# A change to a kernel

A Trainium2 kernel in Tile. Each change is traced through the code before it is run; then its result is given, and at the end why.

## The inputs

From the reference program:

~~~python
D_MODEL = 1024
BATCH = 1
SEQ = 256
DEPTH = 1
EPS = 1e-6
NEG = -1e30
SGU_WIDTH = 1024
SGU_GROUPS = 8
SGU_GROUP_DIM = SGU_WIDTH // SGU_GROUPS
CHUNK = 128
ATT_HEADS = 8
ATT_HEAD_DIM = 128
ATT_WIDTH = ATT_HEADS * ATT_HEAD_DIM
MOBA_BLOCK = 256
MOBA_TOPK = 3
Q_BLOCK = 64
NUM_BUCKETS = 32
MAX_DISTANCE = 128
IN_WIDTH = 2 * SGU_WIDTH + 3 * ATT_WIDTH
N_BRANCH = 2
MEM_LEN = 256
X_HEADS = 4
X_HEAD_DIM = 128
X_WIDTH = X_HEADS * X_HEAD_DIM
N_GROUPS = 8
EXPERTS_PER_GROUP = 8
N_EXPERTS = N_GROUPS * EXPERTS_PER_GROUP
TOP_K_EXPERTS = 2
EXPERT_HIDDEN = 512
MOE_BLOCK = 256
kernel_name = 'hybrid_sgu_moba_hmoe_block'
_drawn_inputs = setup_inputs
def setup_inputs(seed: int = 0) -> dict:
    key = jax.random.key(seed)
    ks = jax.random.split(key, 32)
    f32 = jnp.float32
    L = DEPTH
    D = D_MODEL
    def nrm(k, shape, scale):
        return jax.random.normal(k, shape, f32) * scale
    return {
        'x': nrm(ks[0], (BATCH, SEQ, D), 1.0),
        'mem': nrm(ks[1], (BATCH, MEM_LEN, D), 1.0),
        'norm_mix': 1.0 + nrm(ks[2], (L, D), 0.1),
        'w_in': nrm(ks[3], (L, D, IN_WIDTH), D ** -0.5),
        'w_gate': nrm(ks[4], (L, D, N_BRANCH * D), D ** -0.5),
        'b_gate': nrm(ks[5], (L, N_BRANCH * D), 0.1),
        'sgu_norm': 1.0 + nrm(ks[6], (L, SGU_WIDTH), 0.1),
        'w_spatial': nrm(ks[7], (L, SGU_GROUPS, CHUNK, CHUNK), CHUNK ** -0.5),
        'b_spatial': 1.0 + nrm(ks[8], (L, SGU_GROUPS, CHUNK), 0.1),
        'w_branch_a': nrm(ks[9], (L, SGU_WIDTH, D), SGU_WIDTH ** -0.5),
        'w_branch_b': nrm(ks[10], (L, ATT_WIDTH, D), ATT_WIDTH ** -0.5),
        'rel_bias': nrm(ks[11], (NUM_BUCKETS, ATT_HEADS), 0.3),
        'w_o': nrm(ks[12], (L, D, D), D ** -0.5),
        'norm_x': 1.0 + nrm(ks[13], (L, D), 0.1),
        'norm_mem': 1.0 + nrm(ks[14], (L, D), 0.1),
        'w_xq': nrm(ks[15], (L, D, X_WIDTH), D ** -0.5),
        'w_xkv': nrm(ks[16], (L, D, 2 * X_WIDTH), D ** -0.5),
        'w_xo': nrm(ks[17], (L, X_WIDTH, D), X_WIDTH ** -0.5),
        'norm_ffn': 1.0 + nrm(ks[18], (L, D), 0.1),
        'w_router_group': nrm(ks[19], (L, D, N_GROUPS), D ** -0.5),
        'b_router_group': nrm(ks[20], (L, N_GROUPS), 0.01),
        'w_router_expert': nrm(ks[21], (L, D, N_EXPERTS), D ** -0.5),
        'b_router_expert': nrm(ks[22], (L, N_EXPERTS), 0.01),
        'w_e_gate': nrm(ks[23], (L, N_EXPERTS, D, EXPERT_HIDDEN), D ** -0.5),
        'w_e_up': nrm(ks[24], (L, N_EXPERTS, D, EXPERT_HIDDEN), D ** -0.5),
        'w_e_down': nrm(ks[25], (L, N_EXPERTS, EXPERT_HIDDEN, D), EXPERT_HIDDEN ** -0.5),
        'norm_final': 1.0 + nrm(ks[26], (D,), 0.1),
    }
def setup_inputs(seed=0):
    import zlib
    import numpy as np
    out = dict(_drawn_inputs(seed))
    spreads = {}
    factors = {'norm_x': 3.729, 'b_router_group': 12.647, 'b_router_expert': 7.508}
    for name, (base, spread) in spreads.items():
        noise = np.random.default_rng([zlib.crc32(name.encode()), seed]).standard_normal(out[name].shape)
        drawn = base * np.exp(spread * noise) if base else spread * noise
        out[name] = jnp.asarray(drawn.astype(out[name].dtype))
    for name, factor in factors.items():
        out[name] = (out[name] * factor).astype(out[name].dtype)
    return out
~~~

## The kernel

This version passes the check below. Parts that the changes do not touch are left out, as marked.

~~~python
import math
from contextlib import ExitStack
import numpy as np
import concourse.bass as bass
import concourse.tile as tile
from concourse import mybir
from concourse.masks import make_identity
from concourse._compat import with_exitstack
F32 = mybir.dt.float32
F32R = mybir.dt.float32r
BF16 = mybir.dt.bfloat16
I32 = mybir.dt.int32
AF = mybir.ActivationFunctionType
ALU = mybir.AluOpType
AX = mybir.AxisListType
PSUM = bass.MemoryType.PSUM
DRAM = bass.MemoryType.DRAM
P = 128
D = 1024
T = 256
KC = D // P
EPS = 1e-6
NEG = -1e30
NE, NG, EPG = 64, 8, 8
EH = 512
SLOTS = 32
GE = 4
NGRP = NE // GE
HEADS, XHEADS = 8, 4
NBIG = 20
NBIG2 = 3
WARM0, WARM = 11, 16
CAPS = (9, 12, 14, 15, 13)
SPLIT_BUFS, SPLIT_K = 3, 4
MAGIC = float(0x5F3759DF)
PACKED = [("v", 4), ("u", 4), ("wa", 4), ("g", 8), ("k", 4), ("q", 4), ("va", 4), ("wb", 4), ("wo", 4),
          ("xk", 2), ("xq", 2), ("xv", 2), ("xo", 2)]
def _dense_index(name, i):
    base = 0
    for n, c in PACKED:
        if n == name:
            return base + i
        base += c
ORDER = [(n, i) for n, c in (("v", 4), ("u", 4), ("g", 8), ("va", 4)) for i in range(c)]
# ... lines 45 to 48 left out
def block_kernel(ctx, tc, x, xt, mem, memt, wp, par, wrp, brt, wsp, bsp, rel, oneh, gfin, weg, weu, wed, out):
    nc = tc.nc
    V, S, G, PE = nc.vector, nc.scalar, nc.gpsimd, nc.tensor
    const = ctx.enter_context(tc.tile_pool(name="const", bufs=1))
    big = ctx.enter_context(tc.tile_pool(name="big", bufs=NBIG))
    dram = ctx.enter_context(tc.tile_pool(name="dram", bufs=1, space=DRAM))
    live = {"w": 0, "a": 0, "x": 0}
    made = [0]
    extra = []
    def slot(name, shape=(P, 2048), dtype=F32, kind="a"):
        live[kind] += 1
        made[0] += 1
        assert live["w"] + live["a"] <= NBIG, (name, live)
        pool = extra[0] if kind == "x" else big
        return pool.tile(list(shape), dtype, tag="big", name=f"{name}_{made[0]}")
    def drop(n=1, kind="a"):
        live[kind] -= n
    pieces = [(wp[_dense_index(name, i)], (P, 2048)) for name, i in ORDER]
    def up_pieces(w, g, h):
        ws = w[g * GE:(g + 1) * GE].rearrange("e (p k) n -> p e k n", p=P)[:, :, 4 * h:4 * h + 4, :]
        if g == 0 and h == 0 and w is weg:
            return [(ws[:, :, k], (P, GE, EH)) for k in range(4)]
        return [(ws[:, e], (P, 4, EH)) for e in range(GE)]
    def down_pieces(g):
        ws = wed[g * GE:(g + 1) * GE].rearrange("e (j p) n -> p e j n", p=P)
        if g + 1 < NGRP:
            return [(ws[:, e, 2 * h:2 * h + 2], (P, 2, D)) for h in range(2) for e in range(GE)]
        halves = [(ws[:, e, 2 * h:2 * h + 2, n * 512:(n + 1) * 512], (P, 2, 512))
                  for n in range(2) for h in range(2 - n) for e in range(GE)]
        return halves + [(ws[:, e, j, 512:], (P, 512)) for j in (2, 3) for e in range(GE)]
    for g in range(NGRP):
        for h in range(2):
            pieces += up_pieces(weg, g, h) + up_pieces(weu, g, h)
        pieces += down_pieces(g)
    loaded = {}
    nxt, used, cap = [0], [0], [6]
    def pump():
        while nxt[0] < len(pieces):
            if extra and live["x"] < NBIG2:
                kind = "x"
            elif live["w"] < cap[0] and live["w"] + live["a"] < NBIG:
                kind = "w"
            else:
                break
            src, shape = pieces[nxt[0]]
            t = slot("w", shape, kind=kind)
            nc.sync.dma_start(t, src)
            loaded[nxt[0]] = (t, kind)
            nxt[0] += 1
    taken = []
    def take():
        i = used[0]
        used[0] += 1
        t, kind = loaded.pop(i)
        taken.append(kind)
        return t
    def done():
        while taken:
            live[taken.pop()] -= 1
        pump()
    h = const.tile([P, 2, D], F32, name="h")
    prm = const.tile([P, 56], F32, name="prm")
    nc.sync.dma_start(prm, par)
    g_mix, g_x, g_mem, g_sgu, g_ffn, b_gate = (
        prm[:, 0:8], prm[:, 8:16], prm[:, 16:24], prm[:, 24:32], prm[:, 32:40], prm[:, 40:56])
    xT = slot("xT", (P, KC, T))
    for c in range(4):
        if c % 2 == 0:
            loaded[c // 2] = (slot("w", kind="w"), "w")
        cs = slice(c % 2 * 1024, c % 2 * 1024 + 1024)
        nc.sync.dma_start(xT[:, 2 * c:2 * c + 2], xt[:, 2 * c:2 * c + 2])
        nc.sync.dma_start(loaded[c // 2][0][:, cs], pieces[c // 2][0][:, cs])
    nxt[0] = 2
    cap[0] = 3
    pump()
    nc.sync.dma_start(h, x.rearrange("(t p) d -> p t d", p=P))
    cap[0] = 6
    pump()
    ident = const.tile([P, P], F32, name="ident")
    make_identity(nc, ident)
    ss4, ss3 = const.tile([P, 2, 2], F32, name="ss4"), const.tile([P, 2], F32, name="ss3")
    lg = const.tile([P, 2, 72], F32, name="lg")
    brB = const.tile([P, 72], F32, name="brB")
    warm = const.tile([P, 1], F32, name="warm")
    S.activation(warm, ident[:, 0:1], AF.Gelu_apprx_tanh)
    def keep_warm(ps, n):
        for _ in range(n):
            PE.matmul(ps[:, :P], ident, ident, start=True, stop=True)
    def rsqrt_of(pool, ss, n, name, rest=None):
        w = ss.shape[1]
        m = pool.tile([P, w], F32, tag="rs_m", name="rs_m", bufs=2)
        m3 = pool.tile([P, w], F32, tag="rs_3", name="rs_3", bufs=2)
        t = pool.tile([P, w], F32, tag="rs_t", name="rs_t", bufs=2)
        u = pool.tile([P, w], F32, tag="rs_u", name="rs_u", bufs=2)
        y = pool.tile([P, w], F32, tag=name, name=name, bufs=1)
        if rest is None:
            V.tensor_scalar(m, ss, 1.0 / n, EPS, op0=ALU.mult, op1=ALU.add)
        else:
            V.scalar_tensor_tensor(m, ss, 1.0 / n, rest, op0=ALU.mult, op1=ALU.add)
        V.tensor_scalar(y.bitcast(I32), m.bitcast(I32), -0.5, MAGIC, op0=ALU.mult, op1=ALU.add)
        V.tensor_scalar(m3, m, -27.0 / 1024.0, None, op0=ALU.mult)
        def squared(by):
            for c in range(w):
                cs = slice(c, c + 1)
                V.scalar_tensor_tensor(t[:, cs], y[:, cs], y[:, cs], by[:, cs], op0=ALU.mult, op1=ALU.mult)
        squared(m)
        V.scalar_tensor_tensor(u, t, -10.0 / 3.0, t, op0=ALU.add, op1=ALU.mult)
        V.scalar_tensor_tensor(y, u, 5.0, y, op0=ALU.add, op1=ALU.mult)
        squared(m3)
        V.scalar_tensor_tensor(y, t, 0.5625, y, op0=ALU.add, op1=ALU.mult)
        return y
    with ExitStack() as ph:
        spl = ph.enter_context(tc.tile_pool(name="spl", bufs=SPLIT_BUFS))
        sm = ph.enter_context(tc.tile_pool(name="sm", bufs=2))
        acc = ph.enter_context(tc.tile_pool(name="acc", bufs=4, space=PSUM))
        tpp = ph.enter_context(tc.tile_pool(name="tpp", bufs=2, space=PSUM))
        atp = ph.enter_context(tc.tile_pool(name="atp", bufs=2, space=PSUM))
        def one(name, shape, dtype=F32):
            return sm.tile(list(shape), dtype, tag=name, name=name, bufs=1)
        newest = [None, None]
        def after_split():
            both = ExitStack()
            for ins in newest:
                both.enter_context(tc.issue_after(ins.ins))
            return both
        def split(src, shape):
            hi = spl.tile(shape, F32R, tag="hi", name="hi")
            lo = spl.tile(shape, F32R, tag="lo", name="lo")
            newest[0] = S.activation(hi, src, AF.Copy)
            newest[1] = V.tensor_sub(lo, src, hi.bitcast(F32))
            return hi, lo
        def parts(hi, lo, src, scale=None):
            if scale is None:
                a = S.activation(hi, src, AF.Copy)
                v = V.tensor_sub(lo, src, hi.bitcast(F32))
            else:
                a = S.activation(hi, src, AF.Copy, scale=scale)
                v = V.scalar_tensor_tensor(lo, src, scale, hi.bitcast(F32), op0=ALU.mult, op1=ALU.subtract)
            return a, v
        def to_features(xs, gam, hi, lo):
            for kp in range(KC // 2):
                tp = tpp.tile([P, 2, T], F32, tag="tp", name="tp")
                for j in range(2):
                    k = 2 * kp + j
                    for t in range(2):
                        PE.transpose(tp[:, j, t * P:(t + 1) * P], xs[:, t, k * P:(k + 1) * P], ident)
                for j in range(2):
                    k = 2 * kp + j
                    parts(hi[:, k], lo[:, k], tp[:, j], gam[:, k:k + 1])
        def mx_tile(name):
            return sm.tile([P, 2, T], F32, tag="mx", name=name, bufs=3)
        def squares(src, ss):
            junk = mx_tile("junk")
            S.activation(junk.rearrange("p a b -> p (a b)").bitcast(BF16), src, AF.Square, accum_out=ss)
        def row_of(r, name):
            rp = tpp.tile([P, T], F32, tag="tp", name="rp")
            for t in range(2):
                PE.matmul(rp[:, t * P:(t + 1) * P], r[:, t:t + 1].to_broadcast([P, P]), ident, start=True, stop=True)
            row = sm.tile([P, T], F32, tag="row", name=name, bufs=1)
            S.activation(row, rp, AF.Copy)
            return row[:, None, :].to_broadcast([P, 2, T])
        def feature_out(c, xh, xl, evac):
            w = take().rearrange("p (k n) -> p k n", k=KC)
            ps = acc.tile([P, 2, T], F32, tag="acc", name="acc")
            for m in range(2):
                for k0 in range(0, KC, 2 * SPLIT_K):
                    wh, wl = split(w[:, k0:k0 + 2 * SPLIT_K, m * P:(m + 1) * P], [P, 2 * SPLIT_K, P])
                    for k in range(k0, k0 + 2 * SPLIT_K):
                        PE.matmul(ps[:, m], wh[:, k - k0], xh[:, k], start=(k == 0), stop=False)
                        PE.matmul(ps[:, m], wh[:, k - k0], xl[:, k], start=False, stop=False)
                        PE.matmul(ps[:, m], wl[:, k - k0], xh[:, k], start=False, stop=(k == KC - 1))
            done()
            evac(c, ps)
        def token_out(c, kpieces, xh, xl, evac, before=None):
            ps = [acc.tile([P, 512], F32, tag="acc", name="acc") for _ in range(2)]
# ... lines 224 to 241 left out
        if WARM0:
            keep_warm(acc.tile([P, 512], F32, tag="acc", name="idle"), WARM0)
        xh, xl = slot("xh", (P, KC, T), F32R), slot("xl", (P, KC, T), F32R)
        rows = {}
        def x_parts(k0, k1):
            for k in range(k0, k1):
                rows["last"] = parts(xh[:, k], xl[:, k], xT[:, k], g_mix[:, k:k + 1])
# ... lines 249 to 254 left out
        G.affine_select(wspt, wspt, pattern=[[0, 8], [1, P]], compare_op=ALU.is_ge, fill=0.0, base=0,
                        channel_multiplier=-1)
        vg = slot("vg", (P, 2, D))
        ssv = one("ssv", [P, 2])
        def v_evac(c, t, ps):
            S.activation(vg[:, t, c * 512:(c + 1) * 512], ps, AF.Gelu_apprx_tanh, scale=rows["x"][:, t:t + 1])
        def input_rms():
            ssx = one("ssx", [P, 2])
            for t in range(2):
                squares(h[:, t], ssx[:, t:t + 1])
            rows["x"] = rsqrt_of(sm, ssx, D, "rx")
            rows["xB"] = row_of(rows["x"], "rxB")
# ... lines 267 to 270 left out
        def between(k):
            if k == 4:
                with after_split():
                    input_rms()
                    for t in range(2):
                        v_evac(0, t, ps0[t])
# ... lines 277 to 284 left out
        def u_evac(c, ps):
            t = mx_tile("ut")
            V.tensor_tensor(t, ps, rxB, op=ALU.mult)
            S.activation(uT[:, 2 * c:2 * c + 2], t, AF.Gelu_apprx_tanh)
# ... lines 289 to 291 left out
        oht = sm.tile([P, 384], F32, tag="s", name="oht", bufs=4)[:32]
        nc.sync.dma_start(relt, rel)
        nc.sync.dma_start(oht, oneh)
        bp = atp.tile([HEADS, 384], F32, tag="at", name="bp")
        PE.matmul(bp, relt, oht, start=True, stop=True)
        bs = sm.tile([P, 384], F32, tag="s", name="bs", bufs=4)[:HEADS]
        V.tensor_copy(bs[:, :256], bp[:, :256])
        V.memset(bs[:, 256:], NEG)
        brow = dram.tile([HEADS, 384], F32, name="brow")
        skew = dram.tile([HEADS, P, 384], F32, name="skew")
        bias = slot("bias", (P, HEADS, 256))
        nc.sync.dma_start(brow, bs)
        nc.sync.dma_start(skew, bass.AP(tensor=brow.tensor, offset=brow.offset, ap=[[384, HEADS], [0, P], [1, 384]]))
        nc.sync.dma_start(bias, bass.AP(tensor=skew.tensor, offset=skew.offset + 127,
                                        ap=[[383, P], [P * 384, HEADS], [1, 256]]))
        gates = [slot("g0", (P, KC, T)), slot("g1", (P, KC, T))]
        def gate_evac(c, ps):
            t = mx_tile("gt")
            V.tensor_tensor(t, ps, rxB, op=ALU.mult)
            for m in range(2):
                k = 2 * c + m
                S.activation(gates[k // 8][:, k % 8], t[:, m], AF.Sigmoid, bias=b_gate[:, k:k + 1])
        uh, ul = slot("uh", (P, KC, T), F32R), slot("ul", (P, KC, T), F32R)
        def sgu_mix(gp):
            mp = atp.tile([P, 2, T], F32, tag="at", name="mp")
# ... lines 317 to 333 left out
        def va_evac(c, t, ps):
            S.activation(va[:, t, c * 512:(c + 1) * 512], ps, AF.Copy, scale=rx[:, t:t + 1])
# ... lines 336 to 339 left out
        def k_evac(c, ps):
            V.tensor_tensor(kT[:, 2 * c:2 * c + 2], ps, rxB, op=ALU.mult)
        def q_evac(c, ps):
            V.tensor_tensor(qT[:, 2 * c:2 * c + 2], ps, rxB, op=ALU.mult)
# ... lines 344 to 346 left out
        def scores(hd):
            sp = atp.tile([P, 384], F32, tag="at", name="sp")
            PE.matmul(sp[:, :256], qT[:, hd, P:], kT[:, hd, :], start=True, stop=True)
            PE.matmul(sp[:, 256:], qT[:, hd, :P], kT[:, hd, :P], start=True, stop=True)
            s = sm.tile([P, 384], F32, tag="s", name="s", bufs=4)
            V.scalar_tensor_tensor(s[:, :256], sp[:, :256], sc, bias[:, hd], op0=ALU.mult, op1=ALU.add)
            V.scalar_tensor_tensor(s[:, 256:], sp[:, 256:], sc, bias[:, hd, P:], op0=ALU.mult, op1=ALU.add)
            nm = sm.tile([P, 2], F32, tag="nm", name="nm")
            V.tensor_reduce(nm[:, 0:1], s[:, :256], axis=AX.X, op=ALU.max, negate=True)
            V.tensor_reduce(nm[:, 1:2], s[:, 256:], axis=AX.X, op=ALU.max, negate=True)
            su = sm.tile([P, 2], F32, tag="su", name="su")
            S.activation(s[:, :256], s[:, :256], AF.Exp, bias=nm[:, 0:1], accum_out=su[:, 0:1])
            S.activation(s[:, 256:], s[:, 256:], AF.Exp, bias=nm[:, 1:2], accum_out=su[:, 1:2])
            ri = sm.tile([P, 2], F32, tag="ri", name="ri")
# ... lines 361 to 364 left out
        def mix_values(hd):
            s = probs.pop(hd)
            pt = tpp.tile([P, 384], F32, tag="tp", name="pt")
            PE.transpose(pt[:, :P], s[:, 256:], ident)
            PE.transpose(pt[:, P:256], s[:, :P], ident)
            PE.transpose(pt[:, 256:], s[:, P:256], ident)
            pT = sm.tile([P, 384], F32, tag="s", name="pT", bufs=4)
            S.activation(pT, pt, AF.Copy)
            op = atp.tile([P, T], F32, tag="at", name="op")
            PE.matmul(op, va[:, 0, hd * P:(hd + 1) * P], pT[:, :256], start=True, stop=False)
            PE.matmul(op[:, P:], va[:, 1, hd * P:(hd + 1) * P], pT[:, 256:], start=False, stop=True)
            parts(ah[:, hd], al[:, hd], op)
        def ya_evac(c, ps):
            cs = slice(2 * c, 2 * c + 2)
            V.tensor_mul(gates[0][:, cs], gates[0][:, cs], ps)
# ... lines 380 to 401 left out
        def merge(c, ps):
            cs = slice(2 * c, 2 * c + 2)
            t = mx_tile("mt")
            V.tensor_mul(t, ps, gates[1][:, cs])
            V.tensor_add(t, t, gates[0][:, cs])
            parts(mh[:, cs], ml[:, cs], t)
# ... lines 408 to 410 left out
        def add_h(c, t, ps):
            V.tensor_add(h[:, t, c * 512:(c + 1) * 512], h[:, t, c * 512:(c + 1) * 512], ps)
# ... lines 413 to 429 left out
        def kx_evac(c, ps):
            V.tensor_tensor(kxT[:, 2 * c:2 * c + 2], ps, rmB, op=ALU.mult)
# ... lines 432 to 441 left out
        V.tensor_scalar(rys, ry, sc, None, op0=ALU.mult)
        qx = slot("qx")[:, :1024].rearrange("p (h t) -> p h t", h=XHEADS)
        wr = []
        for n in range(2):
            half = sm.tile([P, 384], F32, tag="s", name="wr", bufs=4)[:, :4 * 72].rearrange("p (k n) -> p k n", k=4)
# ... lines 447 to 450 left out
        def xscores(hd):
            sp = atp.tile([P, 2, T], F32, tag="at", name="xsp")
            for t in range(2):
                PE.matmul(sp[:, t], qx[:, hd, t * P:(t + 1) * P], kxT[:, hd], start=True, stop=True)
            nm = sm.tile([P, 2], F32, tag="nm", name="xnm")
# ... lines 456 to 458 left out
            su = sm.tile([P, 2], F32, tag="su", name="xsu")
# ... lines 460 to 462 left out
            ri = sm.tile([P, 2], F32, tag="ri", name="xri")
# ... lines 464 to 476 left out
        for hd in range(XHEADS):
            pr = probs.pop(hd)
            pt = tpp.tile([P, 2, T], F32, tag="tp", name="xpt")
# ... lines 480 to 484 left out
            op = atp.tile([P, T], F32, tag="at", name="xop")
# ... lines 486 to 489 left out
        lps = [atp.tile([P, 72], F32, tag="at", name="lp") for _ in range(2)]
        def h3_squares(n):
            for t in range(2):
                junk = acc.tile([P, 512], F32, tag="acc", name="junk3")
                S.activation(junk, h[:, t, n * 512:(n + 1) * 512], AF.Square, accum_out=ss4[:, t, n:n + 1])
        def turn(kp):
            tp = tpp.tile([P, 2, T], F32, tag="tp", name="tp3")
            turned[kp] = mx_tile("x3T")
            for j in range(2):
                k = 2 * kp + j
                for t in range(2):
                    PE.transpose(tp[:, j, t * P:(t + 1) * P], h[:, t, k * P:(k + 1) * P], ident)
                if j == 0:
                    V.tensor_scalar(turned[kp][:, j], tp[:, j], g_ffn[:, k:k + 1], None, op0=ALU.mult)
                else:
                    S.activation(turned[kp][:, j], tp[:, j], AF.Copy, scale=g_ffn[:, k:k + 1])
        turned = {}
        def logits(kp):
            for j in range(2):
                k = 2 * kp + j
                for t in range(2):
                    mm = PE.matmul(lps[t], turned[kp][:, j, t * P:(t + 1) * P], wr[k],
                                   start=(k == 0), stop=(k == KC - 1))
            return mm
        def between(k):
            if k:
                turn(0)
                turn(1)
                h3_squares(0)
                V.tensor_scalar(ss3, ss4[:, :, 0], 1.0 / D, EPS, op0=ALU.mult, op1=ALU.add)
# ... lines 520 to 529 left out
        mm = logits(3)
        for t in range(2):
            V.scalar_tensor_tensor(lg[:, t], lps[t], r3[:, t:t + 1], brB, op0=ALU.mult, op1=ALU.add)
        if WARM:
            with tc.issue_after(mm.ins):
                keep_warm(acc.tile([P, 512], F32, tag="acc", name="idle"), WARM)
    extra.append(ctx.enter_context(tc.tile_pool(name="big2", bufs=NBIG2)))
    mo = ctx.enter_context(tc.tile_pool(name="mo", bufs=1))
    ps_g = ctx.enter_context(tc.tile_pool(name="ps_g", bufs=1, space=PSUM))
    ps_u = ctx.enter_context(tc.tile_pool(name="ps_u", bufs=1, space=PSUM))
    ps_a = ctx.enter_context(tc.tile_pool(name="ps_a", bufs=1, space=PSUM))
    ps_t = ctx.enter_context(tc.tile_pool(name="ps_t", bufs=2, space=PSUM))
    def mt(name, shape, dtype=F32, bufs=1):
        return mo.tile(list(shape), dtype, tag=name, name=name, bufs=bufs)
    pump()
    iom = mt("iom", [P, 2, 8])
    G.iota(iom, pattern=[[0, 2], [-1, 8]], base=8, channel_multiplier=0, allow_small_or_imprecise_dtypes=True)
    low = mt("low", [P, 8, 8])
    G.memset(low, 1.0)
    G.affine_select(low, low, pattern=[[1, 8], [-1, 8]], compare_op=ALU.is_gt, fill=0.0, base=0, channel_multiplier=0)
    ios = mt("ios", [P, SLOTS])
    G.iota(ios, pattern=[[1, SLOTS]], base=1, channel_multiplier=0, allow_small_or_imprecise_dtypes=True)
    io128 = mt("io128", [P, P])
    G.iota(io128, pattern=[[1, P]], base=1, channel_multiplier=0, allow_small_or_imprecise_dtypes=True)
    io64 = mt("io64", [P, NE])
    G.iota(io64, pattern=[[-1, NE]], base=NE, channel_multiplier=0, allow_small_or_imprecise_dtypes=True)
    tri = mt("tri", [P, 2, P], BF16)
    G.memset(tri, 1.0)
# ... lines 558 to 560 left out
    def bc8(a):
        return a.to_broadcast([P, 2, 8])
    gm = mt("gm", [P, 2, 1])
    V.tensor_reduce(gm, gl, axis=AX.X, op=ALU.max)
    gc = mt("gc", [P, 2, 8])
    V.tensor_tensor(gc, gl, bc8(gm), op=ALU.is_ge)
    V.tensor_mul(gc, gc, iom)
    gb = mt("gb", [P, 2, 1])
    V.tensor_reduce(gb, gc, axis=AX.X, op=ALU.max)
    og = mt("og", [P, 2, 8])
    V.tensor_tensor(og, gc, bc8(gb), op=ALU.is_equal)
# ... lines 572 to 575 left out
    V.tensor_tensor(ev, el.rearrange("p t (g j) -> p t g j", g=8), og[:, :, :, None].to_broadcast(sq8), op=ALU.mult)
    V.tensor_reduce(es, ev.rearrange("p t g j -> p t j g"), axis=AX.X, op=ALU.add)
    mine, other = es[:, :, :, None].to_broadcast(sq8), es[:, :, None, :].to_broadcast(sq8)
    V.tensor_tensor(ev, other, mine, op=ALU.is_equal)
    V.tensor_tensor(ev2[:, :, :, 1], other, mine, op=ALU.is_gt)
    V.tensor_tensor(ev, ev, low[:, None, :, :].to_broadcast(sq8), op=ALU.mult)
    V.tensor_reduce(ahead, ev2.rearrange("p t j a i -> p t j (a i)"), axis=AX.X, op=ALU.add)
    wt = mt("wt", [P, 2, NE])
    ab = mt("ab", [P, 2, NE], BF16)
# ... lines 585 to 587 left out
    rp = ps_u.tile([P, 3, NE], F32, tag="u", name="rp")
    PE.matmul(rp[:, 0], tri[:, 1], ab[:, 0], start=True, stop=True)
    PE.matmul(rp[:, 1], tri[:, 0], ab[:, 0], start=True, stop=False)
    PE.matmul(rp[:, 1], tri[:, 1], ab[:, 1], start=False, stop=True)
    PE.matmul(rp[:, 2], tri[:, 0], ab[:, 0], start=True, stop=False)
    PE.matmul(rp[:, 2], tri[:, 0], ab[:, 1], start=False, stop=True)
    rk = mt("rk", [P, 2, NE])
    def pick(g):
        gt = mt("gt", [P, 2, P])
        for t in range(2):
            x = rk[:, t, g * GE:(g + 1) * GE]
            V.tensor_tensor(gt[:, t].rearrange("p (e s) -> p e s", e=GE), x[:, :, None].to_broadcast([P, GE, SLOTS]),
                            ios[:, None, :].to_broadcast([P, GE, SLOTS]), op=ALU.is_equal)
        return gt
    for es_ in (slice(0, GE), slice(GE, NE)):
        V.scalar_tensor_tensor(rk[:, :, es_], rp[:, 0:2, es_], 1.0, ab[:, :, es_], op0=ALU.add, op1=ALU.mult)
        if es_.start == 0:
            gt = pick(0)
    g3b = g_ffn[:, :, None].to_broadcast([P, KC, P])
    def gather_chunks(xg, gt, k0, size):
        ks = slice(k0, k0 + size)
        xp = ps_t.tile([P, size, P], F32, tag="t", name="xp")
        for k in range(size):
            for t in range(2):
                PE.matmul(xp[:, k], h[:, t, (k0 + k) * P:(k0 + k + 1) * P], gt[:, t], start=(t == 0), stop=(t == 1))
        V.tensor_tensor(xg[:, ks], xp, g3b[:, ks], op=ALU.mult)
    def gather(gt):
        xg = mt("xg", [P, KC, P])
        for k0 in (0, 4):
            gather_chunks(xg, gt, k0, 4)
        return xg
    def by_slot(gt, gw):
        cp = ps_t.tile([P, T + 1], F32, tag="t", name="cp")
        for t in range(2):
            PE.transpose(cp[:, t * P:(t + 1) * P], gw[:, t], ident)
        for t in range(2):
            PE.matmul(cp[:, T:], gt[:, t], r3[:, t:t + 1], start=(t == 0), stop=(t == 1))
        cw = mt("cw", [P, T + 1], bufs=2)
        S.activation(cw, cp, AF.Copy)
        return cw
    def weigh(g, gt):
        gw = mt("gw", [P, 2, P])
        for t in range(2):
            w = wt[:, t, g * GE:(g + 1) * GE]
            G.tensor_tensor(gw[:, t].rearrange("p (e s) -> p e s", e=GE),
                            gt[:, t].rearrange("p (e s) -> p e s", e=GE),
                            w[:, :, None].to_broadcast([P, GE, SLOTS]), op=ALU.mult)
        return by_slot(gt, gw)
    silu = [None]
    def hidden(ws, pg, pu, cw):
        sg, hd, hT = ws[:, 0:512], ws[:, 512:1024], ws[:, 1024:1536].rearrange("p (j n) -> p j n", j=4)
        silu[0] = S.activation(sg, pg, AF.Silu, scale=cw[:, T:])
        V.scalar_tensor_tensor(hd, pu, cw[:, T:], sg, op0=ALU.mult, op1=ALU.mult)
        hp = ps_t.tile([P, 4, P], F32, tag="t", name="hp")
        for j in range(4):
            PE.transpose(hp[:, j], hd[:, j * P:(j + 1) * P], ident)
        S.activation(hT, hp, AF.Copy)
        return hT
    y_acc = [[ps_a.tile([P, 512], F32, tag=f"a{t}{n}", name=f"a{t}{n}") for n in range(2)] for t in range(2)]
    def combine(ws, py, cw, n, first=False, last=True):
        ns = slice(n * 512, (n + 1) * 512)
        S.activation(ws[:, ns], py[n], AF.Copy)
        for t in range(2):
            mm = PE.matmul(y_acc[t][n], cw[:, t * P:(t + 1) * P], ws[:, ns], start=first, stop=last)
        return mm
    xg = mt("xg", [P, KC, P])
    for k0 in (0, 2):
        gather_chunks(xg, gt, k0, 2)
    ge = mt("ge", [P, 2, 8])
    gz = mt("gz", [P, 2, 1])
    V.tensor_tensor(ge, gl, bc8(gm), op=ALU.subtract)
    S.activation(ge, ge, AF.Exp)
    V.tensor_reduce(gz, ge, axis=AX.X, op=ALU.add)
    m1, t8 = mt("m1", [P, 2, 1]), mt("t8", [P, 2, 8])
    V.tensor_reduce(m1, es, axis=AX.X, op=ALU.max)
    V.tensor_tensor(t8, es, bc8(m1), op=ALU.subtract)
    S.activation(t8, t8, AF.Exp)
    V.scalar_tensor_tensor(t8, ahead, 1.5, t8, op0=ALU.is_lt, op1=ALU.mult)
    w1 = mt("w1", [P, 2, 1])
    V.tensor_reduce(w1, t8, axis=AX.X, op=ALU.add)
    V.tensor_mul(w1, w1, gz)
    V.reciprocal(w1, w1)
    V.tensor_mul(t8, t8, bc8(w1))
    V.tensor_tensor(wt.rearrange("p t (g j) -> p t g j", g=8), og[:, :, :, None].to_broadcast(sq8),
                    t8[:, :, None, :].to_broadcast(sq8), op=ALU.mult)
    jobs = mt("jobs", [P, NE])
    job2 = mt("job2", [P, NE])
    V.tensor_scalar(jobs, rp[:, 2], float(SLOTS), None, op0=ALU.is_gt)
    V.tensor_scalar(job2, rp[:, 2], float(SLOTS + P), None, op0=ALU.is_gt)
    V.tensor_add(jobs, jobs, job2)
    njf = mt("njf", [P, 1])
    V.tensor_reduce(njf, jobs, axis=AX.X, op=ALU.add)
    nji = mt("nji", [P, 1], I32)
    V.tensor_copy(nji, njf)
    ssf = mt("ssf", [P, 2, 2])
    sf, root = mt("sf", [P, 2]), mt("root", [P, 2])
    eps = mt("eps", [P, 1])
    eps_root = mt("eps_root", [P, 1])
    G.memset(eps, EPS)
    def finish(t, n):
        ns = slice(n * 512, (n + 1) * 512)
        hp = h[:, t].rearrange("q (k p) -> q p k", k=KC)[:, n * 64:(n + 1) * 64, :]
        V.tensor_tensor(hn[:, t, ns].rearrange("q (p k) -> q p k", k=KC), hp,
                        y_acc[t][n].rearrange("q (p k) -> q p k", k=KC), op=ALU.add)
        if t == 0:
            S.activation(fo[:, t, ns], hn[:, t, ns], AF.Square, accum_out=ssf[:, t, n:n + 1])
        else:
            V.scalar_tensor_tensor(fo[:, t, ns], hn[:, t, ns], 1.0, hn[:, t, ns], op0=ALU.mult, op1=ALU.mult,
                                   accum_out=ssf[:, t, n:n + 1])
        G.tensor_mul(hg[:, t, ns], hn[:, t, ns], gf[:, ns])
    def finish_root():
        V.tensor_add(sf, ssf[:, :, 0], ssf[:, :, 1])
        S.activation(root, sf, AF.Sqrt, scale=1.0 / D, bias=eps)
    gps = []
    for g in range(NGRP):
        final = g + 1 == NGRP
        cap[0] = NBIG - (1 if g + 4 < NGRP else 5)
        if g + 4 == NGRP:
            gfr = slot("gf")
        if g + 3 == NGRP:
            nc.sync.dma_start(gfr[0:1, D:], gfin)
        if g + 2 == NGRP:
            gf = gfr[:, :D]
            V.memset(gf[0:1, :P], 1.0)
            for n in range(2):
                gp = ps_t.tile([P, 512], F32, tag="t", name="gp")
                PE.matmul(gp, gf[0:1, :P], gfr[0:1, D + n * 512:D + (n + 1) * 512], start=True, stop=True)
                gps.append(gp)
            for n in range(2):
                S.activation(gf[:, n * 512:(n + 1) * 512], gps[n], AF.Copy)
        pg = ps_g.tile([P, EH], F32, tag="g", name="pg")
        pu = ps_u.tile([P, EH], F32, tag="u", name="pu")
        for hh in range(2):
            for po_ in (pg, pu):
                by_chunk = g == 0 and hh == 0 and po_ is pg
                wg = [] if by_chunk else [take() for _ in range(GE)]
                for k in range(4):
                    if by_chunk:
                        wk = take()
                    for e in range(GE):
                        es_ = slice(SLOTS * e, SLOTS * (e + 1))
                        PE.matmul(po_[es_], xg[:, 4 * hh + k, es_], wk[:, e] if by_chunk else wg[e][:, k],
                                  start=(hh == 0 and k == 0), stop=(hh == 1 and k == 3))
                    if by_chunk:
                        done()
                        if k in (1, 3):
                            gather_chunks(xg, gt, k + 3, 2)
                if not by_chunk:
                    done()
        if g == 0:
            cw = weigh(0, gt)
        ws = slot("ws")
        hT = hidden(ws, pg, pu, cw)
        cw_now = cw
        if not final:
            gt = pick(g + 1)
            xg, cw = gather(gt), weigh(g + 1, gt)
        else:
            fo, hg, hn = slot("fo", (P, 2, D)), slot("hg", (P, 2, D)), slot("hn", (P, 2, D))
        py = [ps_t.tile([P, 512], F32, tag="t", name="py") for _ in range(2)]
        def down(j, n, wd):
            for e in range(GE):
                es_ = slice(SLOTS * e, SLOTS * (e + 1))
                PE.matmul(py[n][es_], hT[:, j, es_], wd[e], start=(j == 0), stop=(j == 3))
        if not final:
            for hh in range(2):
                wd = [take() for _ in range(GE)]
                for j in range(2):
                    for n in range(2):
                        down(2 * hh + j, n, [w[:, j, n * 512:(n + 1) * 512] for w in wd])
                done()
            for n in range(2):
                combine(ws, py, cw_now, n, g == 0, False)
        else:
            for hh in range(2):
                wd = [take() for _ in range(GE)]
                for j in range(2):
                    down(2 * hh + j, 0, [w[:, j] for w in wd])
                done()
            mm = combine(ws, py, cw_now, 0)
            for t in range(2):
                finish(t, 0)
            with tc.issue_after(silu[0].ins):
                S.activation(eps_root, eps, AF.Sqrt)
            with tc.issue_after(mm.ins):
                wd = [take() for _ in range(GE)]
                for j in range(2):
                    down(j, 1, [w[:, j] for w in wd])
                done()
                for j in range(2, 4):
                    down(j, 1, [take() for _ in range(GE)])
                done()
                combine(ws, py, cw_now, 1)
                for t in range(2):
                    finish(t, 1)
            finish_root()
        drop()
        pump()
    nj = nc.values_load(nji[0:1, 0:1], min_val=0, max_val=16)
    with tc.If(nj > 0):
        with tc.For_i(0, nj, 1):
            e64 = mt("ev2", [P, 2, 8, 2, 8]).rearrange("p a b c d -> p (a b c d)")
            c64, o64, t64 = (e64[:, i * NE:(i + 1) * NE] for i in range(3))
            V.tensor_scalar(c64, jobs, 0.0, None, op0=ALU.is_gt)
            V.tensor_mul(c64, c64, io64)
            b64 = mt("b64", [P, 1])
            V.tensor_reduce(b64, c64, axis=AX.X, op=ALU.max)
            V.tensor_scalar(o64, c64, b64, None, op0=ALU.is_equal)
            base = mt("base", [P, 1])
            V.tensor_mul(t64, o64, jobs)
            V.tensor_reduce(base, t64, axis=AX.X, op=ALU.add)
            V.tensor_scalar(base, base, float(P), float(SLOTS - P), op0=ALU.mult, op1=ALU.add)
            V.tensor_sub(jobs, jobs, o64)
            eif, eii = mt("eif", [P, 1]), mt("eii", [P, 1], I32)
            V.tensor_scalar(eif, b64, -1.0, float(NE), op0=ALU.mult, op1=ALU.add)
            V.tensor_copy(eii, eif)
            ei = nc.values_load(eii[0:1, 0:1], engines=(mybir.EngineType.SP,), min_val=0, max_val=NE - 1)
            gt, gw = mt("gt", [P, 2, P]), mt("gw", [P, 2, P])
            re_, we_ = mt("re", [P, 2]), mt("we", [P, 2])
            for t in range(2):
                V.tensor_mul(t64, rk[:, t], o64)
                V.tensor_reduce(re_[:, t:t + 1], t64, axis=AX.X, op=ALU.add)
                V.tensor_sub(re_[:, t:t + 1], re_[:, t:t + 1], base)
                V.tensor_mul(t64, wt[:, t], o64)
                V.tensor_reduce(we_[:, t:t + 1], t64, axis=AX.X, op=ALU.add)
                V.tensor_scalar(gt[:, t], io128, re_[:, t:t + 1], None, op0=ALU.is_equal)
                V.tensor_scalar(gw[:, t], io128, re_[:, t:t + 1], we_[:, t:t + 1], op0=ALU.is_equal, op1=ALU.mult)
            xg, cw = gather(gt), by_slot(gt, gw)
            pg = ps_g.tile([P, EH], F32, tag="g", name="pgo")
            pu = ps_u.tile([P, EH], F32, tag="u", name="puo")
            for hh in range(2):
                for po_, w in ((pg, weg), (pu, weu)):
                    wo = big.tile([P, 4, EH], F32, tag="big", name="wo")
                    nc.sync.dma_start(
                        wo, w[bass.ds(ei, 1)].rearrange("o (p k) n -> p (o k) n", p=P)[:, 4 * hh:4 * hh + 4, :])
                    for k in range(4):
                        PE.matmul(po_, xg[:, 4 * hh + k], wo[:, k], start=(hh == 0 and k == 0),
                                  stop=(hh == 1 and k == 3))
            ws = big.tile([P, 2048], F32, tag="big", name="wso")
            hT = hidden(ws, pg, pu, cw)
            py = [ps_t.tile([P, 512], F32, tag="t", name="pyo") for _ in range(2)]
            for hh in range(2):
                wo = big.tile([P, 2, D], F32, tag="big", name="wdo")
                nc.sync.dma_start(
                    wo, wed[bass.ds(ei, 1)].rearrange("o (j p) n -> p (o j) n", p=P)[:, 2 * hh:2 * hh + 2, :])
                for j in range(2):
                    for n in range(2):
                        PE.matmul(py[n], hT[:, 2 * hh + j], wo[:, j, n * 512:(n + 1) * 512],
                                  start=(hh == 0 and j == 0), stop=(hh == 1 and j == 1))
            for n in range(2):
                combine(ws, py, cw, n)
        for t in range(2):
            for n in range(2):
                finish(t, n)
        finish_root()
    rf, sq = mt("rf", [P, 2]), mt("sq", [P, 2])
    V.tensor_scalar(sf, sf, -0.5 / D, -0.5 * EPS, op0=ALU.mult, op1=ALU.add)
    V.reciprocal(rf, root)
    for t in range(2):
        ts = slice(t, t + 1)
        V.scalar_tensor_tensor(sq[:, ts], rf[:, ts], rf[:, ts], sf[:, ts], op0=ALU.mult, op1=ALU.mult)
    for t in range(2):
        ts = slice(t, t + 1)
        V.scalar_tensor_tensor(rf[:, ts], sq[:, ts], 1.5, rf[:, ts], op0=ALU.add, op1=ALU.mult)
    ov = out.rearrange("(t p) d -> p t d", p=P)
    for n in range(2):
        ns = slice(n * 512, (n + 1) * 512)
        V.tensor_scalar(fo[:, 0, ns], hg[:, 0, ns], rf[:, 0:1], None, op0=ALU.mult)
        S.activation(fo[:, 1, ns], hg[:, 1, ns], AF.Copy, scale=rf[:, 1:2])
        nc.sync.dma_start(ov[:, 0, ns], fo[:, 0, ns])
        nc.scalar.dma_start(ov[:, 1, ns], fo[:, 1, ns])
def _by_feature(w):
    return w.reshape(8, P, -1, 256).transpose(2, 1, 0, 3).reshape(-1, P, 2048)
def _by_token(w):
    return w.reshape(w.shape[0] // 512, 4, P, -1, 512).transpose(3, 0, 2, 1, 4).reshape(-1, P, 2048)
def _rows_down(a):
    return a.T.reshape(8, P, T).transpose(1, 0, 2)
def _distance_buckets():
    dist = 255 - np.arange(384)
    n = np.maximum(dist, 0)
    nf = np.maximum(n, 1).astype(np.float32)
    large = 16 + (np.log(nf / np.float32(16)) / np.float32(math.log(128 / 16)) * np.float32(16)).astype(np.int32)
    bucket = np.where(n < 16, n, np.minimum(large, 31))
    return ((np.arange(32)[:, None] == bucket) & (dist >= 0)).astype(np.float32)
def _arrays(x, mem, norm_mix, w_in, w_gate, b_gate, sgu_norm, w_spatial, b_spatial, w_branch_a, w_branch_b,
            rel_bias, w_o, norm_x, norm_mem, w_xq, w_xkv, w_xo, norm_ffn, w_router_group, b_router_group,
# ... lines 874 to 886 left out
    wr = wr[perm].reshape(8, P, 72).transpose(1, 0, 2)
    return {
        "x": x[0][:, perm], "xt": _rows_down(x[0]), "mem": mem[0], "memt": _rows_down(mem[0]), "wp": np.concatenate(dense), "par": par, "wrp": wr,
        "brt": np.concatenate([b_router_group[0], b_router_expert[0]])[None],
# ... lines 891 to 894 left out
def kernel(**inputs):
    import concourse.bacc as _bacc
    from concourse.bass_utils import run_bass_kernel_spmd as _run
    nc = _bacc.Bacc("TRN2", target_bir_lowering=False, num_devices=1)
    arrays, args = {}, []
    for name, a in _arrays(**{k: np.asarray(v) for k, v in inputs.items()}).items():
        a = np.ascontiguousarray(a)
        arrays[f"in_{name}"] = a
        args.append(nc.dram_tensor(f"in_{name}", a.shape, mybir.dt.from_np(a.dtype), kind="ExternalInput").ap())
    args.append(nc.dram_tensor("out_0", (T, D), F32, kind="ExternalOutput").ap())
    with tile.TileContext(nc) as tc:
        block_kernel(tc, *args)
    r = _run(nc, [arrays], core_ids=[0])
    return r.results[0]["out_0"].reshape(1, T, D)
~~~

## The check

Each version is built for the chip and then run in the instruction-level simulator with its race detector on. The run must end, and the outputs must be finite and agree with the reference within bounds. A version can fail by a data race, a semaphore race, a deadlock, NaN or inf, wrong values, a read of memory that it has not written, or a refusal by the build. The simulator fills memory that was never written with NaN and refuses most reads of bytes that still belong to an earlier tile. Tile gives a tile its slot at its first write; tiles of one tag take their slots in the order in which the code first writes them, while other ready work may be reordered; a deadlock over slots is found when the kernel is built.

## Change 1, to the kernel above

~~~diff
--- before.py
+++ after.py
@@ -32,6 +32,8 @@
 WARM0, WARM = 11, 16
 CAPS = (9, 12, 14, 15, 13)
 SPLIT_BUFS, SPLIT_K = 3, 4
+BLOCKS = [(0, 512), (512, 768), (768, 1024)]
+WARM_END = 3
 MAGIC = float(0x5F3759DF)
 PACKED = [("v", 4), ("u", 4), ("wa", 4), ("g", 8), ("k", 4), ("q", 4), ("va", 4), ("wb", 4), ("wo", 4),
           ("xk", 2), ("xq", 2), ("xv", 2), ("xo", 2)]
@@ -71,11 +73,8 @@
         return [(ws[:, e], (P, 4, EH)) for e in range(GE)]
     def down_pieces(g):
         ws = wed[g * GE:(g + 1) * GE].rearrange("e (j p) n -> p e j n", p=P)
-        if g + 1 < NGRP:
-            return [(ws[:, e, 2 * h:2 * h + 2], (P, 2, D)) for h in range(2) for e in range(GE)]
-        halves = [(ws[:, e, 2 * h:2 * h + 2, n * 512:(n + 1) * 512], (P, 2, 512))
-                  for n in range(2) for h in range(2 - n) for e in range(GE)]
-        return halves + [(ws[:, e, j, 512:], (P, 512)) for j in (2, 3) for e in range(GE)]
+        return [(ws[:, e, 2 * h:2 * h + 2, lo:hi], (P, 2, hi - lo))
+                for lo, hi in (BLOCKS if g + 1 == NGRP else [(0, D)]) for h in range(2) for e in range(GE)]
     for g in range(NGRP):
         for h in range(2):
             pieces += up_pieces(weg, g, h) + up_pieces(weu, g, h)
@@ -644,12 +643,12 @@
         S.activation(hT, hp, AF.Copy)
         return hT
     y_acc = [[ps_a.tile([P, 512], F32, tag=f"a{t}{n}", name=f"a{t}{n}") for n in range(2)] for t in range(2)]
-    def combine(ws, py, cw, n, first=False, last=True):
-        ns = slice(n * 512, (n + 1) * 512)
-        S.activation(ws[:, ns], py[n], AF.Copy)
-        for t in range(2):
-            mm = PE.matmul(y_acc[t][n], cw[:, t * P:(t + 1) * P], ws[:, ns], start=first, stop=last)
-        return mm
+    def sums(t, lo, hi):
+        return y_acc[t][lo // 512][:, lo % 512:lo % 512 + hi - lo]
+    def combine(ws, py, dst, cw, lo, hi, first=False, last=False):
+        S.activation(ws[:, lo:hi], py, AF.Copy)
+        for t in range(2):
+            PE.matmul(dst[t], cw[:, t * P:(t + 1) * P], ws[:, lo:hi], start=first, stop=last)
     xg = mt("xg", [P, KC, P])
     for k0 in (0, 2):
         gather_chunks(xg, gt, k0, 2)
@@ -679,25 +678,34 @@
     V.tensor_reduce(njf, jobs, axis=AX.X, op=ALU.add)
     nji = mt("nji", [P, 1], I32)
     V.tensor_copy(nji, njf)
-    ssf = mt("ssf", [P, 2, 2])
-    sf, root = mt("sf", [P, 2]), mt("root", [P, 2])
-    eps = mt("eps", [P, 1])
-    eps_root = mt("eps_root", [P, 1])
+    ssf = mt("ssf", [P, 2, len(BLOCKS)])
+    mean, half = mt("mean", [P, 2]), mt("half", [P, 2])
+    eps, root = mt("eps", [P, 1]), mt("root", [P, 2])
+    rf, sq = mt("rf", [P, 2]), mt("sq", [P, 2])
     G.memset(eps, EPS)
-    def finish(t, n):
-        ns = slice(n * 512, (n + 1) * 512)
-        hp = h[:, t].rearrange("q (k p) -> q p k", k=KC)[:, n * 64:(n + 1) * 64, :]
-        V.tensor_tensor(hn[:, t, ns].rearrange("q (p k) -> q p k", k=KC), hp,
-                        y_acc[t][n].rearrange("q (p k) -> q p k", k=KC), op=ALU.add)
-        if t == 0:
-            S.activation(fo[:, t, ns], hn[:, t, ns], AF.Square, accum_out=ssf[:, t, n:n + 1])
+    ov = out.rearrange("(t p) d -> p t d", p=P)
+    def squares_of(t, b, src):
+        lo, hi = BLOCKS[b]
+        S.activation(fo[:, t, lo:hi], src, AF.Square, accum_out=ssf[:, t, b:b + 1])
+        ts = slice(t, t + 1)
+        if b + 1 < len(BLOCKS):
+            V.tensor_scalar(mean[:, ts], ssf[:, t, b:b + 1], 1.0 / D, mean[:, ts] if b else EPS, op0=ALU.mult, op1=ALU.add)
         else:
-            V.scalar_tensor_tensor(fo[:, t, ns], hn[:, t, ns], 1.0, hn[:, t, ns], op0=ALU.mult, op1=ALU.mult,
-                                   accum_out=ssf[:, t, n:n + 1])
-        G.tensor_mul(hg[:, t, ns], hn[:, t, ns], gf[:, ns])
-    def finish_root():
-        V.tensor_add(sf, ssf[:, :, 0], ssf[:, :, 1])
-        S.activation(root, sf, AF.Sqrt, scale=1.0 / D, bias=eps)
+            S.activation(root[:, ts], ssf[:, t, b:b + 1], AF.Sqrt, scale=1.0 / D, bias=mean[:, ts])
+            V.scalar_tensor_tensor(half[:, ts], ssf[:, t, b:b + 1], 1.0 / D, mean[:, ts], op0=ALU.mult, op1=ALU.add)
+            V.tensor_scalar(half[:, ts], half[:, ts], -0.5, None, op0=ALU.mult)
+    def weighted(t, b, src):
+        lo, hi = BLOCKS[b]
+        V.tensor_mul(hg[:, t, lo:hi], src, gf[:, lo:hi])
+    def norm(t):
+        ts = slice(t, t + 1)
+        V.reciprocal(rf[:, ts], root[:, ts])
+        V.scalar_tensor_tensor(sq[:, ts], rf[:, ts], rf[:, ts], half[:, ts], op0=ALU.mult, op1=ALU.mult)
+        V.scalar_tensor_tensor(rf[:, ts], sq[:, ts], 1.5, rf[:, ts], op0=ALU.add, op1=ALU.mult)
+        S.activation(fo[:, t, :512], hg[:, t, :512], AF.Copy, scale=rf[:, ts])
+        V.tensor_scalar(fo[:, t, 512:], hg[:, t, 512:], rf[:, ts], None, op0=ALU.mult)
+        nc.scalar.dma_start(ov[:, t, :512], fo[:, t, :512])
+        nc.sync.dma_start(ov[:, t, 512:], fo[:, t, 512:])
     gps = []
     for g in range(NGRP):
         final = g + 1 == NGRP
@@ -744,43 +752,66 @@
             xg, cw = gather(gt), weigh(g + 1, gt)
         else:
             fo, hg, hn = slot("fo", (P, 2, D)), slot("hg", (P, 2, D)), slot("hn", (P, 2, D))
-        py = [ps_t.tile([P, 512], F32, tag="t", name="py") for _ in range(2)]
-        def down(j, n, wd):
-            for e in range(GE):
-                es_ = slice(SLOTS * e, SLOTS * (e + 1))
-                PE.matmul(py[n][es_], hT[:, j, es_], wd[e], start=(j == 0), stop=(j == 3))
+        def down(j, py, e, wd):
+            es_ = slice(SLOTS * e, SLOTS * (e + 1))
+            return PE.matmul(py[es_], hT[:, j, es_], wd, start=(j == 0), stop=(j == 3))
         if not final:
+            py = [ps_t.tile([P, 512], F32, tag="t", name="py") for _ in range(2)]
             for hh in range(2):
                 wd = [take() for _ in range(GE)]
                 for j in range(2):
                     for n in range(2):
-                        down(2 * hh + j, n, [w[:, j, n * 512:(n + 1) * 512] for w in wd])
+                        for e in range(GE):
+                            down(2 * hh + j, py[n], e, wd[e][:, j, n * 512:(n + 1) * 512])
                 done()
             for n in range(2):
-                combine(ws, py, cw_now, n, g == 0, False)
+                combine(ws, py[n], [y_acc[t][n] for t in range(2)], cw_now, n * 512, (n + 1) * 512, g == 0)
+            if g == 0:
+                for t in range(2):
+                    for n in range(2):
+                        hv = h[:, t].rearrange("q (k p) -> q p k", k=KC)[:, n * 64:(n + 1) * 64, :]
+                        PE.matmul(y_acc[t][n].rearrange("q (p k) -> q p k", k=KC), ident, hv, start=False, stop=False)
         else:
-            for hh in range(2):
-                wd = [take() for _ in range(GE)]
-                for j in range(2):
-                    down(2 * hh + j, 0, [w[:, j] for w in wd])
-                done()
-            mm = combine(ws, py, cw_now, 0)
-            for t in range(2):
-                finish(t, 0)
             with tc.issue_after(silu[0].ins):
-                S.activation(eps_root, eps, AF.Sqrt)
-            with tc.issue_after(mm.ins):
-                wd = [take() for _ in range(GE)]
-                for j in range(2):
-                    down(j, 1, [w[:, j] for w in wd])
-                done()
-                for j in range(2, 4):
-                    down(j, 1, [take() for _ in range(GE)])
-                done()
-                combine(ws, py, cw_now, 1)
+                S.activation(rf[:, 0:1], eps, AF.Sqrt)
+            for b, (lo, hi) in enumerate(BLOCKS):
+                at_end = b + 1 == len(BLOCKS)
+                py = ps_t.tile([P, hi - lo], F32, tag="t", name="py")
+                dst = [sums(t, lo, hi) for t in range(2)]
+                if at_end:
+                    for t in range(2):
+                        V.tensor_copy(hn[:, t, lo:hi], dst[t])
+                    dst = [p.tile([P, hi - lo], F32, tag=n, name=f"end{t}") for t, (p, n) in
+                           enumerate(((ps_g, "g"), (ps_u, "u")))]
+                    for t in range(2):
+                        PE.matmul(dst[t], ident, hn[:, t, lo:hi], start=True, stop=False)
+                for hh in range(2):
+                    if at_end and hh:
+                        for e in range(GE):
+                            wd = take()
+                            for j in range(2):
+                                mm = down(2 + j, py, e, wd[:, j])
+                            if e + 1 < GE:
+                                with tc.issue_after(mm.ins):
+                                    keep_warm(idle, WARM_END)
+                    else:
+                        wd = [take() for _ in range(GE)]
+                        for j in range(2):
+                            for e in range(GE):
+                                mm = down(2 * hh + j, py, e, wd[e][:, j])
+                        if at_end:
+                            idle = ps_t.tile([P, P], F32, tag="t", name="idle")
+                            with tc.issue_after(mm.ins):
+                                keep_warm(idle, WARM_END)
+                    done()
+                combine(ws, py, dst, cw_now, lo, hi, last=True)
                 for t in range(2):
-                    finish(t, 1)
-            finish_root()
+                    squares_of(t, b, dst[t])
+                    weighted(t, b, dst[t])
+                    if at_end:
+                        norm(t)
+                for t in range(2):
+                    V.tensor_copy(hn[:, t, lo:hi], dst[t])
         drop()
         pump()
     nj = nc.values_load(nji[0:1, 0:1], min_val=0, max_val=16)
@@ -835,27 +866,19 @@
                         PE.matmul(py[n], hT[:, 2 * hh + j], wo[:, j, n * 512:(n + 1) * 512],
                                   start=(hh == 0 and j == 0), stop=(hh == 1 and j == 1))
             for n in range(2):
-                combine(ws, py, cw, n)
-        for t in range(2):
+                S.activation(ws[:, n * 512:(n + 1) * 512], py[n], AF.Copy)
             for n in range(2):
-                finish(t, n)
-        finish_root()
-    rf, sq = mt("rf", [P, 2]), mt("sq", [P, 2])
-    V.tensor_scalar(sf, sf, -0.5 / D, -0.5 * EPS, op0=ALU.mult, op1=ALU.add)
-    V.reciprocal(rf, root)
-    for t in range(2):
-        ts = slice(t, t + 1)
-        V.scalar_tensor_tensor(sq[:, ts], rf[:, ts], rf[:, ts], sf[:, ts], op0=ALU.mult, op1=ALU.mult)
-    for t in range(2):
-        ts = slice(t, t + 1)
-        V.scalar_tensor_tensor(rf[:, ts], sq[:, ts], 1.5, rf[:, ts], op0=ALU.add, op1=ALU.mult)
-    ov = out.rearrange("(t p) d -> p t d", p=P)
-    for n in range(2):
-        ns = slice(n * 512, (n + 1) * 512)
-        V.tensor_scalar(fo[:, 0, ns], hg[:, 0, ns], rf[:, 0:1], None, op0=ALU.mult)
-        S.activation(fo[:, 1, ns], hg[:, 1, ns], AF.Copy, scale=rf[:, 1:2])
-        nc.sync.dma_start(ov[:, 0, ns], fo[:, 0, ns])
-        nc.scalar.dma_start(ov[:, 1, ns], fo[:, 1, ns])
+                ns = slice(n * 512, (n + 1) * 512)
+                for t in range(2):
+                    pt = ps_t.tile([P, 512], F32, tag="t", name="pt")
+                    PE.matmul(pt, cw[:, t * P:(t + 1) * P], ws[:, ns], start=True, stop=True)
+                    V.tensor_add(hn[:, t, ns], hn[:, t, ns], pt)
+        for t in range(2):
+            for b, (lo, hi) in enumerate(BLOCKS):
+                weighted(t, b, hn[:, t, lo:hi])
+                squares_of(t, b, hn[:, t, lo:hi])
+        for t in range(2):
+            norm(t)
 def _by_feature(w):
     return w.reshape(8, P, -1, 256).transpose(2, 1, 0, 3).reshape(-1, P, 2048)
 def _by_token(w):
~~~

### Trace

1. The diff, hunk by hunk.
 - Constants: `BLOCKS` = 512, 256 and 256 columns, and `WARM_END = 3`.
 - `down_pieces`: the final group's pieces become `(P, 2, hi - lo)` in pool `big`/`big2`.
 - `combine` takes one `py`, a list `dst` and columns; `sums` slices `y_acc`.
 - `ssf` is [P,2,3]. `mean`, `half`, `rf` and `sq` are in `mo`. `squares_of`, `weighted` and `norm` replace `finish` and the tail.
 - Group loop: `h` enters `y_acc` by PE at g=0. The final group runs three blocks, with tiles `end0`/`end1` in tags "g"/"u" and `idle` in tag "t".
 - Overflow branch: products go through `pt` (tag "t") into `hn`, then the norm is redone.

2. Piece counts against takes. Blocks (0,512), (512,768) and (768,1024) with h in 0..1 and e in 0..3 give 3*2*4 = 24 pieces.
 - Blocks 0 and 1 take four for each hh. Block 2 takes four at hh=0 and one at a time for e=0..3 at hh=1. That is also 24, in (block, h, e) order.
 - Each piece is [P,2,w], so `wd[e][:, j]` and `wd[:, j]` are [P,w], matching `py` of width w.
 - Does `loaded.pop` miss? The cap is 15, and every `done()` clears `taken` and pumps. Four pieces fit, and the last four are taken before their single `done()`. Closed.

3. Slots of tag "big". `gf`, `ws`, `fo`, `hg` and `hn` make 5, plus cap 15 gives 20 = `NBIG`, so the assert holds.
 - `fo` is first written in `squares_of(0,0,..)`, `hg` in `weighted`, and `hn` in the closing copies of block 0. All three come before block 1's takes.
 - Piece DMAs written earlier in code need only slots of tiles whose last matmuls are earlier still. The unwritten three are already counted live, so no DMA can hold their places. No cycle.

4. `down` at block 2, hh=1, has e outermost. Quadrant e of `py` receives j=0 and 1 at hh=0, then j=2 and 3. `start` is only at j=0 and `stop` at j=3.
 - Does one quadrant's `start` clear another's sum? The Trainium skill (PSUM) states that the clear covers the bank times the quadrants written. Each output is exactly 32 partitions, so the groups are independent.

5. `ws` reuse. `hidden` puts sg in 0:512, hd in 512:1024 and hT in 1024:1536.
 - Block 0's combine writes 0:512 and block 1's writes 512:768, after the hd transposes that produced hT. Block 2 writes 768:1024.
 - `hT` is still read by blocks 1 and 2, and nothing writes above column 1024. Closed.

6. `h` added at g=0. `combine(..., g == 0)` starts each of the four `y_acc` banks with a full 512-column write. Then `PE.matmul(y_acc[t][n].rearrange(...), ident, hv, start=False, stop=False)` adds onto set bits.
 - `hv` is [P,64,8] with steps 1 and 128. The output is [P,64,8] contiguous, 512 fp32, one bank. Output column p*8+k receives h[k*128 + n*64 + p], the mapping that `finish` used.
 - `ident` is its own transpose. `h` is not modified, so later gathers still read the same values.
 - Could the add come before the start? Both write the same PSUM tile from PE, whose matmuls complete in program order, and the tile dependency keeps their order.

7. Last-block sums. Block 1's combine goes to `y_acc[t][1][:, 0:256]` with stop. Block 2 copies `y_acc[t][1][:, 256:512]` to `hn` without any stop on those columns. Is the unstopped read a fault?
 - The skill's PSUM page says `last_mm` behaves as flag 0 and allows a synchronised read of a partial sum.
 - In the passing code, `mix_values` writes `op` with stop=False, stops only `op[:, P:]`, then reads all of `op`. So the build and simulator accept the form.
 - The copied columns hold groups 0..14 plus h. Identity with start=True seeds `end{t}`, and the final combine adds group 15 with start=False over the same 256 columns. Each contribution is counted once.

8. PSUM slots. Before and after: 1 (g) + 1 (u) + 4 (a) + 2 (t) = 8 banks. `end0` takes tag "g" after `silu` has read `pg`. `end1` takes "u" after `hd` has read `pu`. Both reads lie before block 0.
 - Tag "t" in the final group: hp, py0, py1, py2, idle. py2 needs hp and py0 gone, and idle needs py1 gone. py1's release is the combine activation, which needs only block 1's matmuls and earlier.
 - `issue_after(mm.ins)` puts the warm matmuls behind py2 matmuls that do not need idle. No cycle. idle is bound at hh=0 before its use at hh=1.
 - idle is never read, and every warm matmul writes [P,128] with start=True into its own bank.

9. Norm arithmetic. For b=0, mean = ss0/D + EPS. For b=1, mean = ss1/D + mean, a [P,1] fp32 pointer beside an immediate. For b=2, root = sqrt(ss2/D + mean) and half = -0.5*(ss2/D + mean).
 - `norm`: rf = 1/root, sq = rf²·half, rf = (sq+1.5)·rf, the old Newton step. Every column of `mean`, `root` and `half` is written for its t before being read.
 - The table warm-up writes `rf[:, 0:1]` from `eps`, which is memset. The reciprocal overwrites it under a tracked write-after-write.

10. Operands. `weighted` moved from GpSimd to VectorE, which matters because src is now PSUM. It has one PSUM input and `gf` in SBUF, so it is legal.
 - ScalarE's Square and VectorE's multiply and copy touch the same bank. Do they collide? All name the same `y_acc` or `end` tile, and same-bank accesses of two engines within a tile are serialised.
 - `gf` is fully written at g=14.

11. Overflow branch. Both activations of `py[0]` and `py[1]` come before the first `pt`, so both "t" slots are free for the four pt tiles.
 - `V.tensor_add(hn, hn, pt)` has one PSUM input. Was all of `hn` written before? Columns 0:512 and 512:768 came from y_acc after combine, and 768:1024 from `end{t}`. Yes.
 - After the loop, `squares_of` restarts `mean` at b=0 with EPS, so the second norm does not inherit the first sum.

12. Output written twice. The final group's `norm` stores `out` on the scalar and sync queues, and the branch may store it again. A queue does not order DMA completion, so can an older store land last?
 - The branch's `squares_of` writes `fo[:, t, lo:hi]`, the bytes the first DMAs read. Those writes wait for the DMAs' full completion, and the second stores read values produced later. Ordered even if DRAM were not tracked.

13. Leftover names. `sf`, `eps_root`, `finish` and `finish_root` have no remaining printed uses. `half` and `idle` rebind names whose earlier printed uses are over. The new `mo` tiles are a few bytes each.

14. Weighing. No step ended in a fault. The riskiest new access is the read and reseed of the unstopped half bank, closed by `PE.matmul(dst[t], ident, hn[:, t, lo:hi], start=True, stop=False)` and the precedent in `mix_values`. Next is the double store, closed by the `fo` dependency. Residual doubt lies with builder rules for the strided 3-D `hv` operand. The forecast is a pass.

Verdict before the run: it passes the check (chance of passing: 86 in 100).

### Result

The version passed the check.

## Why change 1 passed

A near version deadlocked:

~~~text
DeadlockException: Deadlock detected!
Tile pgo_6816 (needed by I-6733, BassTileLoopBlock from kernel.py::822) is waiting for a slot of tag 'g' of pool 'ps_g' (bufs=1); all of that tag's slots are held by end0_6652.
If the tiles on a line above must be live at the same time, raise bufs= for their tag or give some of them another tag.
  line 931, in kernel: with tile.TileContext(nc) as tc:
~~~

From that version to this one:

~~~diff
--- before.py
+++ after.py
@@ -687,5 +687,5 @@
     def squares_of(t, b, src):
         lo, hi = BLOCKS[b]
-        S.activation(hn[:, t, lo:hi], src, AF.Square, accum_out=ssf[:, t, b:b + 1])
+        S.activation(fo[:, t, lo:hi], src, AF.Square, accum_out=ssf[:, t, b:b + 1])
         ts = slice(t, t + 1)
         if b + 1 < len(BLOCKS):
@@ -775,5 +775,4 @@
             with tc.issue_after(silu[0].ins):
                 S.activation(rf[:, 0:1], eps, AF.Sqrt)
-            totals = []
             for b, (lo, hi) in enumerate(BLOCKS):
                 at_end = b + 1 == len(BLOCKS)
@@ -807,5 +806,4 @@
                     done()
                 combine(ws, py, dst, cw_now, lo, hi, last=True)
-                totals.append(dst)
                 for t in range(2):
                     squares_of(t, b, dst[t])
@@ -813,11 +811,10 @@
                     if at_end:
                         norm(t)
+                for t in range(2):
+                    V.tensor_copy(hn[:, t, lo:hi], dst[t])
         drop()
         pump()
     nj = nc.values_load(nji[0:1, 0:1], min_val=0, max_val=16)
     with tc.If(nj > 0):
-        for t in range(2):
-            for b, (lo, hi) in enumerate(BLOCKS):
-                V.tensor_copy(hn[:, t, lo:hi], totals[b][t])
         with tc.For_i(0, nj, 1):
             e64 = mt("ev2", [P, 2, 8, 2, 8]).rearrange("p a b c d -> p (a b c d)")
~~~

The likeliest breaking point is slot ownership across the overflow branch. `end0` and `end1` take the only slots of tags "g" and "u". `pgo` and `puo`, inside `tc.For_i`, need those same slots.

In this version the last reads of `end0` and `end1` are `V.tensor_copy(hn[:, t, lo:hi], dst[t])` at the end of each block, before `with tc.If(nj > 0)`. Both slots can be free before the conditional begins. The branch then reads and updates `hn`, in SBUF.

The near version kept `dst` in `totals` and copied `totals[b][t]` inside the `If`, ahead of the loop. The message names `pgo_6816`, needed by the loop block, waiting on tag 'g' with bufs=1 held by `end0_6652`. Textually the copies precede the loop, yet the slot stayed held. Likely, a tile made outside and read inside the `If` is released only after the whole block, which contains the waiting loop. Tile's description says an `If` is scheduled as one discrete unit; the message does not state the release point. Tag "u" has the same shape, but the message does not name it.

The deciding rule, one slot per tag with a holder still live, comes from the message. The passing copies satisfy it. The deadlock gives no program. Behaviour on a chip was not run.

The trace in hindsight. The forecast was right. The step that came nearest was 8: one bank each for "g" and "u", with `end0` and `end1` following `pg` and `pu`. It did not continue to `pgo` and `puo`. Step 11 checked only tag "t" in the branch, though it correctly placed the sums in `hn`. So the main risk was left unclosed.

One false step, 13: "`half` and `idle` rebind names". In the printed code before the change, `idle` occurs only as the string `name="idle"`; only `half` was a variable.

The counts of 24 pieces, 20 slots and 8 banks hold. The pass settles the builder doubt over the strided `hv` operand. Whether the simulated run entered the branch is not shown.

To carry over. When a change keeps a PSUM tile from the main path for use in a conditional, check that its last read precedes the `If` whenever a loop inside needs the same single-buffer tag.
